# A change to a kernel

A Trainium2 kernel in raw Bass. Each change is traced through the code before it is run; then its result is given, and at the end why.

## The inputs

From the reference program:

~~~python
D_MODEL = 1024
BATCH = 1
SEQ = 512
DEPTH = 2
DEC_BATCH = 8
DEC_SEQ = 1
PAST_LEN = 2048
PAGE_SIZE = 128
PLE_DIM = 256
N_MIXERS = 2
N_A = (DEPTH + 1) // 2
N_B = DEPTH // 2
EPS = 1e-6
ML_HEADS = 4
ML_DV = D_MODEL // ML_HEADS
ML_DK = ML_DV // 2
ML_CHUNK = 64
ML_HK = ML_HEADS * ML_DK
ML_IN = 2 * ML_HK + 2 * D_MODEL + 2 * ML_HEADS
FORGET_BIAS = 3.0
SW_HEADS = 16
SW_KV_HEADS = 4
SW_HD = D_MODEL // SW_HEADS
SW_GROUP = SW_HEADS // SW_KV_HEADS
WINDOW = 128
SW_BLOCK = WINDOW
SW_IN = (SW_HEADS + 2 * SW_KV_HEADS) * SW_HD
ROPE_THETA = 10000.0
D_FF = 2816
CONV_W = 3
kernel_name = "hybrid_mlstm_swa_convffn_decode_step"
_drawn_inputs = setup_inputs
def setup_inputs(seed: int = 0) -> dict:
    key = jax.random.key(seed)
    ks = iter(jax.random.split(key, 32))
    def nrm(shape, scale=1.0):
        return jax.random.normal(next(ks), shape, jnp.float32) * scale
    nbuf = min(WINDOW, PAST_LEN)
    D = D_MODEL
    return {
        "x_prompt": nrm((BATCH, SEQ, D)),
        "x_sample": nrm((DEC_BATCH, DEC_SEQ, D)),
        "p_prompt": nrm((DEPTH, BATCH, SEQ, PLE_DIM)),
        "p_sample": nrm((DEPTH, DEC_BATCH, DEC_SEQ, PLE_DIM)),
        "state_mlstm_C": nrm((N_A, DEC_BATCH, ML_HEADS, ML_DK, ML_DV)),
        "state_mlstm_n": nrm((N_A, DEC_BATCH, ML_HEADS, ML_DK)),
        "state_mlstm_m": nrm((N_A, DEC_BATCH, ML_HEADS)),
        "cache_swa_k": nrm((N_B, DEC_BATCH, nbuf, SW_KV_HEADS, SW_HD)),
        "cache_swa_v": nrm((N_B, DEC_BATCH, nbuf, SW_KV_HEADS, SW_HD)),
        "state_conv": nrm((DEPTH, DEC_BATCH, CONV_W - 1, 2 * D_FF)),
        "g_pre_mix": 1.0 + nrm((DEPTH, D), 0.02),
        "g_post_mix": 1.0 + nrm((DEPTH, D), 0.02),
        "g_pre_ffn": 1.0 + nrm((DEPTH, D), 0.02),
        "g_post_ffn": 1.0 + nrm((DEPTH, D), 0.02),
        "g_ple": 1.0 + nrm((DEPTH, D), 0.02),
        "ml_w_in": nrm((N_A, D, ML_IN), D ** -0.5),
        "ml_b_gate": nrm((N_A, 2 * ML_HEADS), 0.1) + jnp.repeat(jnp.array([0.0, FORGET_BIAS], jnp.float32), ML_HEADS),
        "ml_w_out": nrm((N_A, D, D), D ** -0.5),
        "sw_w_in": nrm((N_B, D, SW_IN), D ** -0.5),
        "sw_sinks": nrm((N_B, SW_HEADS), 0.5),
        "sw_w_out": nrm((N_B, SW_HEADS * SW_HD, D), (SW_HEADS * SW_HD) ** -0.5),
        "ffn_w_up": nrm((DEPTH, D, 2 * D_FF), D ** -0.5),
        "ffn_conv_w": nrm((DEPTH, CONV_W, 2 * D_FF), CONV_W ** -0.5),
        "ffn_conv_b": nrm((DEPTH, 2 * D_FF), 0.02),
        "ffn_w_down": nrm((DEPTH, D_FF, D), D_FF ** -0.5),
        "ple_w_proj": nrm((DEPTH, PLE_DIM, D), PLE_DIM ** -0.5),
        "ple_w_gate": nrm((DEPTH, D, D), D ** -0.5),
    }
def setup_inputs(seed=0):
    import zlib
    import numpy as np
    out = dict(_drawn_inputs(seed))
    spreads = {}
    factors = {'g_post_ffn': 3.377, 'g_ple': 200.0, 'sw_sinks': 8.0}
    for name, (base, spread) in spreads.items():
        noise = np.random.default_rng([zlib.crc32(name.encode()), seed]).standard_normal(out[name].shape)
        drawn = base * np.exp(spread * noise) if base else spread * noise
        out[name] = __import__('jax').numpy.asarray(drawn.astype(out[name].dtype))
    for name, factor in factors.items():
        out[name] = (out[name] * factor).astype(out[name].dtype)
    return out
~~~

## The kernel

This version passes the check below. Parts that the changes do not touch are left out, as marked.

~~~python
from contextlib import ExitStack
import concourse.bass as bass
from concourse import mybir
F32 = mybir.dt.float32
F32R = mybir.dt.float32r
BF16 = mybir.dt.bfloat16
ALU = mybir.AluOpType
ACT = mybir.ActivationFunctionType
AXX = mybir.AxisListType.X
P = 128
D = 1024
KT = D // P
SEQ, DEC = 512, 8
T = SEQ + DEC
HT = T // 2
NL = 2
EPS = 1e-6
NH, DV = 4, 256
DK_SCALE = float(P) ** -0.5
NB = SEQ // P
HD = 64
# ... lines 22 to 24 left out
PAST, WINDOW, THETA = 2048, 128, 10000.0
# ... lines 26 to 31 left out
NEG = -1.0e30
# ... lines 33 to 38 stand in the diff
          ("qkv", 12, KT), ("sout", KT, KT),
          ("up1", UP, KT), ("down1", 2 * KT, DKH), ("pw1", 2, KT), ("ple1", KT, KT)]
ORDER = [name for name, _, _ in STAGES]
COUNT = {name: n for name, n, _ in STAGES}
DEPTHK = {name: k for name, _, k in STAGES}
CHUNK0, SLOT, USED, BEFORE = {}, {}, {}, {}
NRING, NEXTRA = 3, 5
FIRST, BESIDE = 7, 5
LASTQ = COUNT["qkv"] - 1
# ... lines 48 to 52 left out
    CHUNK0[_s] = _c
# ... lines 54 to 64 left out
        SLOT[_c], BEFORE[_c] = _slot, _last.get(_slot)
# ... lines 66 to 68 left out
READ0, YREAD0, ACC0, SUM, MA0 = {}, {}, {}, {}, {}
_r = _y = _a = _n = _m = 0
for _s in ORDER:
    READ0[_s], YREAD0[_s], ACC0[_s], MA0[_s] = _r, _y, _a, _m
# ... lines 73 to 85 left out
XSET = {"kv": 0, "mout": KT, "up0": 2 * KT, "ple0": 4 * KT, "qkv": 6 * KT, "sout": 7 * KT, "up1": 7 * KT + 4 * NB + 1,
        "ple1": 9 * KT + 4 * NB + 1}
# ... lines 88 to 93 left out
G_PRE_MIX, G_POST_MIX, G_PRE_FFN, G_POST_FFN, G_PLE = range(5)
# ... lines 95 to 99 left out
SSTEP = 40
STACK = 64 + DEC
STOK = 32 * (NH - 1) + DEC
class Chain:
    def __init__(self, eng, sem):
        self.eng, self.sem, self.n = eng, sem, 0
    def did(self, ins):
        ins.then_inc(self.sem, 1)
        self.n += 1
    def link(self, ins):
        self.did(ins)
        self.eng.wait_ge(self.sem, self.n)
def build(nc, g):
    with ExitStack() as ctx:
        def at(name, shape, offset, dt=F32):
            return nc.alloc_sbuf_tensor_at(name, shape, dt, offset=offset)
        def size(shape, width=4):
            n = width
            for s in shape[1:]:
                n *= s
            return (n + 31) // 32 * 32
# ... lines 121 to 128 left out
        def sem(name):
            return ctx.enter_context(nc.semaphore(name))
        def psum(name, shape):
            return ctx.enter_context(nc.psum_tensor(name, shape, F32))
        sb = Region((nc.sbuf_base + 31) // 32 * 32)
        h = sb("h", [P, KT, T])
        xH_at = sb.top
        xH = sb("xH", [P, KT, T], F32R)
        xL_at = sb.top
        xL = sb("xL", [P, KT, T], F32R)
        blocks = [KMAX] * NRING + [KT] * NEXTRA
        wH, wL, raw = [], [], []
# ... lines 141 to 150 left out
        rotated = at("rotated", [P, 2, T], sb.top)
        sq = sb("sq", [P, 2, T])
        acc = sb("acc", [P, T])
        rstd = sb("rstd", [P, T])
# ... lines 155 to 161 stand in the diff
        taps = sb("taps", [P, 2, 4])
        sst = sb("sst", [P, 8])
# ... lines 164 to 201 left out
        vtoks = at("vtoks", [DEC, NH, DV], ml.top + size([P, NH, P]))
        prob_end = ml.top + size([P, 2, 1280])
# ... lines 204 to 212 stand in the diff
        qmask = ml("qmask", [P, 2, NH, DEC])
        stok = at("stok", [STOK, DV], ml.top)
        kst = ml("kst", [STACK, NH, P], F32R)
# ... lines 216 to 255 left out
        qk = sw("qk", [P, 2 + KT, T])
        pairs = qk[:, 2:2 + KT, :].rearrange("p (g i) t -> p g (i t)", i=2)
        queries = pairs[:, :, 0:2 * SEQ]
        sample_pairs = pairs[:, :, 2 * SEQ:2 * T]
        assert sw.top >= em.top
        vc_at = extra_at + (NEXTRA - 1) * 2 * KT * P * 4
        kc = sw("kc", [P, DEC, 2, WINDOW + 1])
# ... lines 263 to 275 left out
        sp = u[:, 0, 2:3 + WINDOW]
# ... lines 277 to 280 left out
        sums = psum("sums", [P, 2, 512])
        side = psum("side", [P, 2, 512])
        s_const, s_x, s_gain, s_gb = sem("const_in"), sem("x_in"), sem("gain_in"), sem("gate_bias_in")
        s_raw = [sem(f"weights_in{k}") for k in range(NRING + NEXTRA)]
# ... lines 285 to 291 stand in the diff
        s_psum, s_psumr = sem("pre_squares_by_group"), sem("pre_squares_by_group_read")
        s_raw0, s_high0, s_low0 = sem("first_weights_in"), sem("first_weights_high"), sem("first_weights_low")
        s_mm, s_read = sem("chunk_done"), sem("tile_read")
        s_eps, s_h = sem("eps_set"), sem("embedding_added")
        s_xh, s_xr, s_sq, s_squ = sem("x_high"), sem("x_ready"), sem("squared"), sem("squares_summed")
        s_acc, s_ss, s_root, s_rootp = sem("acc_done"), sem("sum_ready"), sem("root_ready"), sem("pre_root_ready")
# ... lines 298 to 303 left out
        s_zero, s_stok, s_st_t = sem("stacks_zero"), sem("num_rows"), sem("num_turned")
# ... lines 305 to 324 left out
        s_made, s_cache = sem("band_made"), sem("caches_in")
        s_swc, s_qz, s_rot, s_rotr, s_swk, s_rope = (sem("window_in"), sem("qpad_zero"), sem("rotated"),
                                                    sem("rot_read"), sem("consts_rounded"), sem("rope_done"))
        s_vt, s_vtr, s_qp, s_sps, s_sz, s_se = (sem("v_turned"), sem("v_turn_read"), sem("qpad_ready"),
# ... lines 329 to 334 stand in the diff
            sem("soft_read_act"), sem("soft_read_dve"), sem("pv_done"))
# ... lines 336 to 347 left out
        def bank(stage, c):
            if stage[:2] == "up":
                return side if c == 2 else tile[c % 2 if c < SPLIT else (c + 1) % 2]
            if stage[:4] == "down":
                return tile[(c + 1) % 2]
            if stage[:3] == "ple":
                return side if c == 2 else tile[(c + 1) % 2 if c < SPLIT else c % 2]
            if stage == "kv":
                return (tile[0], tile[1], side, sums)[c] if c < SPLIT + 1 else tile[c % 2]
            if stage == "qkv" and c == 0:
                return side
            return tile[c % 2]
# ... lines 360 to 376 left out
        def sample_columns():
# ... lines 378 to 385 stand in the diff
        def both_on_act(gi):
# ... lines 387 to 399 stand in the diff
            sp.dma_start(raw[0][:, KT // 2 * P:KT * P], g.weights["kv"][0, :, KT // 2 * P:KT * P]).then_inc(s_raw[0], 16)
            sp.dma_start(h[:, 3:5, :], g.x[:, 3:5, :]).then_inc(s_x_mid, 16)
            sp.dma_start(h[:, 5:KT, :], g.x[:, 5:KT, :]).then_inc(s_x_rest, 16)
            sp.dma_start(raw[1][:, 0:KT * P], g.weights["kv"][1]).then_inc(s_raw[1], 16)
            def load(stage, k):
# ... lines 405 to 414 left out
                if stage == "mout" and k == NRING + 3:
                    sp.wait_ge(s_cps, 16)
                if stage == "mout" and k == NRING + 4:
                    sp.wait_ge(s_afin, NH + 1)
                    sp.wait_ge(s_out, 16 * 5)
                if stage[:3] == "ple" and k == 1:
                    sp.wait_ge(s_mm, CHUNK0["pw" + stage[3]])
                if stage == "sout" and k == NRING:
# ... lines 423 to 429 stand in the diff
                    load(stage, k)
                    if stage == "kv" and k == 2:
                        sp.dma_start(const[:, 0:C_CAUSAL], g.const[:, 0:C_CAUSAL]).then_inc(s_const, 16)
                        sp.dma_start(const[:, C_CAUSAL:], g.const[:, C_CAUSAL:]).then_inc(s_const_rest, 16)
            for k0, k1 in ((0, 4), (4, 6), (6, 7)):
                sp.wait_ge(s_h, KT + k1)
# ... lines 436 to 442 left out
        def band_and_sinks(pool):
# ... lines 444 to 463 left out
            for dst, src in ((kc[:, :, :, 0:WINDOW], g.kc_in), (vc[:], g.vc_in)):
                pool.dma_start(dst, src).then_inc(s_cache, 16)
# ... lines 466 to 469 left out
            clear_between(soft_early)
# ... lines 471 to 476 stand in the diff
            mm.then_inc(s_swk, 1)
# ... lines 478 to 495 left out
        def diagonal(eng, n):
            eng.tensor_tensor(cg[:, 0:SEQ].rearrange("p (b t) -> p b t", b=NB), causal.unsqueeze(1).to_broadcast([P, NB, P]),
                              mspread[n].rearrange("p (b t) -> p b t", b=NB), ALU.subtract).then_inc(s_diag, 1)
        def gated_low(eng, k):
            eng.tensor_tensor(xL[:, k, :], o_tile(k), xH[:, k, :].bitcast(F32), ALU.subtract).then_inc(s_xr, 1)
        @block.gpsimd
# ... lines 502 to 511 stand in the diff
            for b in range(2):
# ... lines 513 to 567 left out
            for layer in range(NL):
# ... lines 569 to 580 left out
                if layer == 0:
                    pool.wait_ge(s_mm, CHUNK0["ple0"] + 1 + NEXTRA)
                    nc.gpsimd.memset(qpad[:], 0.0).then_inc(s_qz, 1)
                    for dst, src in ((sinks[:], g.sinks), (cos_t[:], g.cos_t), (sin_t[:], g.sin_t)):
# ... lines 585 to 591 stand in the diff
                    pool.dma_start(g.k_s, kc[:, :, :, 1:WINDOW + 1]).then_inc(s_out, 16)
                    pool.wait_ge(s_vtr, 3)
                    pool.dma_start(g.v_s[WINDOW - 1], vnew[:]).then_inc(s_out, 16)
                    stored += 4
# ... lines 596 to 598 left out
        def _(act):
            chain = Chain(act, s_act)
            def high(stage, k):
                c = CHUNK0[stage] + k
                j, n = SLOT[c], depth(c) * P
                act.wait_ge(s_raw[j], 16 * USED[c])
                nc.scalar.activation(wH[j][:, 0:n], raw[j][:, 0:n], ACT.Copy).then_inc(s_high, 1)
# ... lines 606 to 624 left out
            def y_unit(stage, y, c, q):
                if stage[:4] == "down":
                    if q == 0:
                        act.wait_ge(s_ma, MA0[stage] + 1)
                    else:
                        act.wait_ge(s_mm, CHUNK0[stage] + COUNT[stage])
                    src, k, acc0 = bank(stage, c)[:, q, 0:HT], c, ACC0[stage] + 1
                else:
                    if q == 0:
# ... lines 634 to 640 stand in the diff
                nc.scalar.activation(sq[:, k % 2, tokens(q)], src, ACT.Square).then_inc(s_yr, 1)
            def first_high(half):
# ... lines 643 to 648 stand in the diff
            for k in range(KT):
# ... lines 650 to 667 left out
            nc.scalar.activation(gpart[:], side[:, 0, 0:HT], ACT.Copy).then_inc(s_gpart, 1)
            high("kv", 3)
            act.wait_ge(s_squ, KT)
            nc.scalar.activation(halves(rstd[:]), sums[:, :, 0:HT], ACT.Sqrt, bias=eps[:, 0:1],
# ... lines 672 to 681 stand in the diff
            nc.scalar.activation(srow[:], srow[:], ACT.Exp).then_inc(s_rexp, 1)
# ... lines 683 to 694 left out
            def turn_read(i):
                act.wait_ge(s_turn, i + 1)
                nc.scalar.activation(turned_to(i)[0], side[:, 1, :].rearrange("p (b c) -> p b c", b=NB),
                                     ACT.Copy).then_inc(s_tra, 1)
# ... lines 699 to 898 left out
            def rotate_part(t, i):
                half = HD // 2
                return nc.scalar.activation(rotated[half * i:half * i + half, t % 2, :],
                                            u[half * (i ^ 1):half * (i ^ 1) + half, t % 2, 0:T], ACT.Copy)
# ... lines 903 to 913 left out
            def turn_read(gi):
                act.wait_ge(s_tu, 2 * gi + (2 if both_on_act(gi) else 1))
                if gi >= 2:
                    act.wait_ge(s_pv, gi - 1)
                n = slice(turned(gi), 3 * P)
                if both_on_act(gi):
                    step = nc.scalar.activation(softT_of(gi)[:, :, n], side[:, :, n], ACT.Copy)
                else:
                    step = nc.scalar.activation(softT_of(gi)[:, 0, n], side[:, 0, n], ACT.Copy)
# ... lines 923 to 929 stand in the diff
                nc.scalar.activation(sp, tile[1][:, 1, 0:WINDOW + 1], ACT.Exp, bias=sst[:, 1:2],
# ... lines 931 to 937 stand in the diff
# ... lines 938 to 953 left out
            for gi in range(BESIDE, groups):
                if gi + 1 < groups:
# ... lines 956 to 969 stand in the diff
            sample_exps()
            feed_forward(1, "sout", y_sw, x_high_samples)
        @block.tensor
        def _(pe):
# ... lines 974 to 982 left out
            def half_product(c, w, x, k, q, out, first, last):
                wh, wl = (t[SLOT[c]][:, w * P:w * P + P] for t in (wH, wL))
                nc.tensor.matmul(out, wh, x[0][:, k, tokens(q)], start=first, stop=False)
                nc.tensor.matmul(out, wh, x[1][:, k, tokens(q)], start=False, stop=False)
                return nc.tensor.matmul(out, wl, x[0][:, k, tokens(q)], start=False, stop=last)
            def weights_ready(c):
                pe.wait_ge(s_low, c + 1)
# ... lines 990 to 1034 left out
            X = (xH, xL)
            def gate_parts(k):
                for q in range(2):
                    j = 2 * (k % 2) + q
# ... lines 1039 to 1058 stand in the diff
                for k in range(k0, k1):
                    if c == 0:
                        pe.wait_ge(s_xr, k + 1)
# ... lines 1062 to 1078 stand in the diff
                for k in range(KT):
# ... lines 1080 to 1087 left out
            for q in range(2):
                mm = nc.tensor.matmul(sums[:, q, 0:HT], ones, acc[:, tokens(q)], start=True, stop=True)
            mm.then_inc(s_squ, KT)
# ... lines 1091 to 1103 stand in the diff
            def turn_tile(i):
# ... lines 1105 to 1226 left out
            def first_units(stage):
                for k0, k1 in ((0, 4), (4, 6), (6, KT)):
                    for c in range(2):
                        if k0 == 0 and c == 1:
                            turn_numerators(NH - 1)
# ... lines 1232 to 1238 stand in the diff
                for k0 in range(KT):
                    if stage == "mout" and q == 0 and k0 < 2:
# ... lines 1241 to 1243 left out
                    c, n = CHUNK0[stage] + k0, KT * q + k0
                    if q == 0:
# ... lines 1246 to 1253 stand in the diff
                        if n == 0 and stage == "sout":
# ... lines 1255 to 1261 stand in the diff
                    if q == 0:
                        between(k0)
# ... lines 1264 to 1435 left out
            def turn(gi):
                if gi >= 1:
                    pe.wait_ge(s_tua, gi)
                    pe.wait_ge(s_tud, min(gi, BOTH))
                if gi == 0:
                    pe.wait_ge(s_swk, 1)
                if gi == BESIDE:
                    pe.wait_ge(s_swk, 2)
                soft = soft_of(gi)
                for half in range(2):
                    pe.wait_ge(s_norm, 2 * gi + half + 1)
                    earlier, later = soft[:, 2 * half, :], soft[:, 2 * half + 1, :]
                    nc.tensor.transpose(side[:, half, 2 * P:3 * P], later[:, P:2 * P], ident)
                    if gi % 4 == 0:
                        mm = nc.tensor.transpose(side[:, half, P:2 * P], earlier[:, P:2 * P], ident)
                    else:
                        nc.tensor.transpose(side[:, half, 0:P], earlier[:, 1:1 + P], ident)
                        nc.tensor.matmul(side[:, half, P:2 * P], later[:, 0:P], ident, is_transpose=True,
                                         start=True, stop=False, skip_group_check=True)
                        mm = nc.tensor.matmul(side[:, half, P:2 * P], earlier[:, 1 + P:1 + 2 * P], ident, is_transpose=True,
                                              start=False, stop=True, skip_group_check=True)
                    mm.then_inc(s_tu, 1)
            def weigh(gi):
# ... lines 1459 to 1470 stand in the diff
                                     start=True, stop=n == 0, skip_group_check=True)
# ... lines 1472 to 1478 left out
                if n > 0:
                    for half in range(2):
                        mm = nc.tensor.matmul(outs[half][1], vst[upper, n - 1, heads[half]],
                                              softT_of(gi)[upper, half, P:2 * P],
                                              start=False, stop=True, skip_group_check=True)
                mm.then_inc(s_pv, 1)
            def sample_scores(c0, c1):
                pe.wait_ge(s_qp, 1)
                pe.wait_ge(s_soft, 4 * NB - 1)
                for c in range(c0, c1):
                    t, j = divmod(c, 4)
                    b, G = 2 * j + t // 2, t % 2
                    mm = nc.tensor.matmul(tile[1][32 * j:32 * j + 32, 1, 0:WINDOW + 1], sample_block(b, G), kc[:, b, G, :],
# ... lines 1492 to 1530 left out
            for c in range(2, COUNT["qkv"]):
                g = c - FIRST
                def attend(k):
                    if g > 0 and k == 0:
                        turn(g - 1)
                    if g >= 0 and k == 1:
# ... lines 1537 to 1544 stand in the diff
                    pe.wait_ge(s_soft, g)
# ... lines 1546 to 1554 stand in the diff
                if gi == groups - 2:
# ... lines 1556 to 1558 left out
                turn(gi)
                if gi > BESIDE:
# ... lines 1561 to 1571 stand in the diff
        def _(dve):
            chain = Chain(dve, s_dve)
            def low(stage, k):
                c = CHUNK0[stage] + k
                j, n = SLOT[c], depth(c) * P
                dve.wait_ge(s_high, c + 1)
                nc.vector.tensor_tensor(wL[j][:, 0:n], raw[j][:, 0:n], wH[j][:, 0:n].bitcast(F32),
                                        ALU.subtract).then_inc(s_low, 1)
# ... lines 1580 to 1621 left out
            def add_unit(stage, c, q):
                dve.wait_ge(s_yr, YREAD0[stage] + KT * q + c + 1)
                dve.wait_ge(s_acc, ACC0[stage] + 1 + (KT - 1) * q + c)
                nc.vector.tensor_tensor(acc[:, tokens(q)], acc[:, tokens(q)], sq[:, c % 2, tokens(q)], ALU.add
                                        ).then_inc(s_acc, 1)
            def clear_acc():
                nc.vector.memset(acc[:], 0.0).then_inc(s_acc, 1)
            def first_low(half):
                dve.wait_ge(s_high if half else s_high0, 1)
                part = slice(half * KT // 2 * P, (half + 1) * KT // 2 * P)
# ... lines 1632 to 1638 stand in the diff
                                    ).then_inc(s_wg, 1)
# ... lines 1640 to 1680 left out
            def shift_rows():
# ... lines 1682 to 1687 left out
                chain.did(nc.vector.tensor_tensor(srow[:, 1, :], ig[:, SEQ:T], mout[:, 1:], ALU.subtract))
                nc.vector.tensor_scalar(srow[:, 2, :], mout[:, 1:], -1.0, None, ALU.mult).then_inc(s_rows, 1)
# ... lines 1690 to 1697 stand in the diff
# ... lines 1698 to 1713 left out
            def turn_read(i):
                dve.wait_ge(s_turn, i + 1)
                if i % 2 == 0:
                    nc.vector.tensor_copy(turned_to(i)[0], side[:, 0, :].rearrange("p (b c) -> p b c", b=NB)
                                          ).then_inc(s_trd, 1)
                if i % 4 == 3:
                    dst = (ktoks, vtoks, vtoks)[i // 4][:].rearrange("b n d -> b (n d)")
                    c = (i // 8) * 512
                    nc.vector.tensor_copy(dst[:, c:c + 512], sums[0:DEC, 0, :]).then_inc(s_tsr, 1)
# ... lines 1723 to 2047 left out
            feed_forward(0, "mout", y_ml, lambda c: None)
# ... lines 2049 to 2055 stand in the diff
                nc.vector.tensor_tensor(cv[:], rotated[:, t % 2, :], sin_t[:], ALU.mult).then_inc(s_rotr, 1)
            def rope_sum(t):
                dve.wait_ge(s_rotr, t - 1)
                if t < 4:
                    last = nc.vector.tensor_tensor(qk[:, t - 2, :], cg[:], cv[:], ALU.add)
# ... lines 2061 to 2071 left out
            def turned_values():
                for i in range(2):
                    dve.wait_ge(s_vt, i + 1)
                    nc.vector.tensor_copy(vst[:, :, i * P:i * P + P], side[:, i, :].rearrange("p (b c) -> p b c", b=NB)
# ... lines 2076 to 2094 stand in the diff
                dve.wait_ge(s_sps, 1)
                chain.link(nc.vector.tensor_reduce(sst[:, 0:1], tile[1][:, 1, 0:WINDOW + 1], AXX, ALU.max, negate=True))
                chain.link(nc.vector.tensor_tensor(sst[:, 1:2], sst[:, 0:1], nsink, ALU.min))
                nc.vector.tensor_tensor(sst[:, 2:3], sst[:, 1:2], nsink, ALU.subtract).then_inc(s_sz, 1)
# ... lines 2099 to 2138 left out
            def normalise(gi):
                k = gi % 2
                lo = first_key(gi)
                dve.wait_ge(s_soft, gi + 1)
                chain.link(nc.vector.reciprocal(sm[:, k, 1, :], sm[:, k, 1, :]))
                for c in range(4):
                    at0 = HD if c % 2 else 1 if gi % 4 else 0
                    keys = soft_of(gi)[:, c, at0 + lo:at0 + 3 * HD]
                    step = nc.vector.tensor_scalar(keys, keys, sm[:, k, 1, c:c + 1], None, ALU.mult)
                    if c % 2:
                        step.then_inc(s_norm, 1)
            def turn_read(gi):
                dve.wait_ge(s_tu, 2 * gi + 2)
                if gi >= 2:
                    dve.wait_ge(s_pv, gi - 1)
                n = slice(turned(gi), 3 * P)
                nc.vector.tensor_copy(softT_of(gi)[:, 1, n], side[:, 1, n]).then_inc(s_tud, 1)
# ... lines 2156 to 2173 stand in the diff
            for c in range(COUNT["qkv"]):
# ... lines 2175 to 2178 left out
                if 0 < c < COUNT["qkv"] - 1:
                    low(*ahead("qkv", c + 2))
# ... lines 2181 to 2189 stand in the diff
                if 2 <= c < LASTQ:
                    rope(c)
# ... lines 2192 to 2203 stand in the diff
                    att_low(gi - 2)
                if gi == 7:
# ... lines 2206 to 2216 stand in the diff
            feed_forward(1, "sout", y_sw, sample_steps)
# ... lines 2218 to 2238 left out
    half = HD // 2
# ... lines 2240 to 2244 left out
def kernel(**inputs):
# ... lines 2246 to 2252 left out
    both = lambda x, y: _features(np, np.concatenate([x, y], axis=0))
    hk = NH * P
    gates = 2 * hk + 2 * D + np.arange(2 * NH)
    kv = seq(hk, NH) + seq(2 * hk, KT)
# ... lines 2257 to 2259 left out
    qkv = seq((NQ + NKV) * HD, 2) + seq(NQ * HD, 2) + list(qcols.reshape(KT, P))
    w_in, w_sw = a["ml_w_in"][0], a["sw_w_in"][0]
    data = {
        "w_kv": _weight_chunks(np, w_in, kv), "w_qo": _weight_chunks(np, w_in, qo),
        "w_mout": _weight_chunks(np, a["ml_w_out"][0], seq(0, KT)),
        "w_qkv": _weight_chunks(np, w_sw, qkv),
        "w_sout": _weight_chunks(np, a["sw_w_out"][0][qcols], seq(0, KT)),
    }
    updown = [c for i in range(FT) for c in (P * i + run, FT * P + P * i + run)]
    for layer in range(NL):
# ... lines 2270 to 2275 left out
        data[f"w_pw{layer}"] = np.ascontiguousarray(
# ... lines 2277 to 2291 stand in the diff
    data["c_in"] = np.ascontiguousarray(a["state_mlstm_C"][0].transpose(0, 2, 1, 3))
# ... lines 2293 to 2310 left out
    outs = {"y": (P, KT, T), "c_p": (P, NH, DV + 1), "m_all": (NH, 1 + DEC), "k_p": (P, 2, WINDOW),
            "v_p": (P, 2, WINDOW), "newrows": (NL, P, UP, 2 + DEC), "conv_old": (NL, P, UP, DEC),
            "c_s": (DEC, P, NH, DV), "n_s": (P, NH, DEC), "k_s": (P, DEC, 2, WINDOW),
            "v_s": (WINDOW, DEC, NKV * HD)}
# ... lines 2315 to 2336 left out
    return tuple(np.ascontiguousarray(x) for x in outputs)
~~~

## The check

Each version is built for the chip and then run in the instruction-level simulator with its race detector on. The run must end, and the outputs must be finite and agree with the reference within bounds. A version can fail by a data race, a semaphore race, a deadlock, NaN or inf, wrong values, a read of memory that it has not written, or a refusal by the build. The simulator fills memory that was never written with NaN and refuses most reads of bytes that still belong to an earlier tile.

## Change 1, to the kernel above

~~~diff
--- before.py
+++ after.py
@@ -33,6 +33,7 @@
 GATE2 = 32
 GROWS = GATE2 + NH
 GIN = KT * 2 * NH
+NGAIN = NL * 5 * KT
 SPLIT = 3
 STAGES = [("kv", 12, KT), ("qo", 12, KT), ("mout", KT, KT),
           ("up0", UP, KT), ("down0", 2 * KT, DKH), ("pw0", 2, KT), ("ple0", KT, KT),
@@ -155,7 +156,9 @@
         convw = sb("convw", [P, UP, 4])
         prev = sb("prev", [P, UP, CW - 1, DEC])
         newrows = sb("newrows", [P, UP, 2 + DEC])
-        gains = sb("gains", [P, NL, 5, KT])
+        front = sb("front", [P, NGAIN + GIN + 2 * GROWS])
+        gains = front[:, 0:NGAIN].rearrange("p (l n k) -> p l n k", l=NL, n=5)
+        gatein = front[:, NGAIN:]
         const = sb("const", [P, C_ALL])
         eps = sb("eps", [P, 1])
         touch = sb("touch", [P, 1])
@@ -204,9 +207,8 @@
         prob = ml("prob", [P, 2, SEQ + 3 * P])
         inter = prob[:, :, SEQ:]
         prob_at = prob_end - size([P, 2, 1280])
-        gatein = at("gatein", [P, GIN + 2 * GROWS], prob_at)
-        wg = at("wg", [P, KT, 32], prob_at + size([P, GIN + 2 * GROWS]))
-        gpart = at("gpart", [P, HT], prob_at + size([P, GIN + 2 * GROWS]) + size([P, KT, 32]))
+        wg = at("wg", [P, KT, 32], prob_at)
+        gpart = at("gpart", [P, HT], prob_at + size([P, KT, 32]))
         state2 = ml("state2", [P, DV + 1])
         ml.top = prob_end
         vmask = ml("vmask", [STACK, 2, NH, DV], F32R)
@@ -285,7 +287,7 @@
         s_high, s_low = sem("weights_high"), sem("weights_low")
         s_x_tile = [sem(f"x_tile_in{k}") for k in range(2)]
         s_x_mid, s_const_rest = sem("x_middle_in"), sem("const_rest_in")
-        s_gatein, s_wg0, s_wg, s_gpart, s_gsum, s_gread = (sem("gate_weights_in"), sem("gate_weights_zero"),
+        s_wg0, s_wg, s_gpart, s_gsum, s_gread = (sem("gate_weights_zero"),
                                                           sem("gate_weights_ready"), sem("gate_parts_read"),
                                                           sem("gate_rows"), sem("gate_rows_read"))
         s_part, s_partr = sem("squares_by_group"), sem("squares_by_group_read")
@@ -329,6 +331,7 @@
                                                sem("sample_scores"), sem("sample_shift"), sem("sample_exp"))
         s_spn, s_spt, s_sptr, s_spv, s_satt = (sem("sample_soft"), sem("sample_turned"), sem("sample_turn_read"),
                                               sem("sample_pv"), sem("sample_att"))
+        s_rotl = sem("last_rotated")
         s_spz, s_spw, s_sprow = sem("sample_soft_zero"), sem("sample_pv_rows"), sem("sample_pv_rows_read")
         s_z, s_soft, s_norm, s_tu, s_tua, s_tud, s_pv = (
             sem("shift_ready"), sem("soft_exp"), sem("soft_ready"), sem("soft_turned"),
@@ -378,8 +381,10 @@
             return qpad[:, NQ:].rearrange("p (c m) -> p c m", m=SSTEP)
         def score_tile(gi):
             return tile[gi % 2 if gi < BESIDE else (gi + 1) % 2]
-        def weighed():
-            return sums[:, :, 0:P].rearrange("p e (c t) -> p c e t", c=2)
+        def weigh_bank(gi):
+            return tile[0] if gi == 4 * NB - 1 else sums
+        def weighed(gi):
+            return weigh_bank(gi)[:, :, 0:P].rearrange("p e (c t) -> p c e t", c=2)
         def att_part(x, gi):
             gp, n = divmod(gi, 4)
             return x[:, 2 * gp:2 * gp + 2, n * P:n * P + P].rearrange("p c (e t) -> p c e t", e=2)
@@ -387,13 +392,12 @@
             return gi >= BOTH
         def turned(gi):
             return P if gi % 4 == 0 else 0
-        def unit_bank(c, q):
-            n = (KT * q + c) % 4
+        def unit_bank(stage, c, q):
+            n = (KT * q + c + (2 if stage == "sout" else 0)) % 4
             return tile[n // 2][:, n % 2, 0:HT]
-        first_weights = g.weights["kv"][0, :, 0:KT // 2 * P]
+        first_weights, front_in = g.weights["kv"][0, :, 0:KT // 2 * P], g.front
         @block.sync
         def _(sp):
-            sp.dma_start(gains[:], g.gains).then_inc(s_gain, 16)
             sp.dma_start(h[:, 0, :], g.x[:, 0, :]).then_inc(s_x, 16)
             sp.dma_start(h[:, 1, :], g.x[:, 1, :]).then_inc(s_x_tile[0], 16)
             sp.dma_start(h[:, 2, :], g.x[:, 2, :]).then_inc(s_x_tile[1], 16)
@@ -423,7 +427,7 @@
                     sp.wait_ge(s_pv, 4 * NB)
                     sp.wait_ge(s_out, 16 * STORED_L0)
                 if stage == "sout" and k == KT - 1:
-                    sp.wait_ge(s_spv, 1)
+                    sp.wait_ge(s_spw, 1)
                 sp.dma_start(raw[SLOT[c]][:, 0:DEPTHK[stage] * P], g.weights[stage][k]).then_inc(s_raw[SLOT[c]], 16)
             for stage in ORDER:
                 for k in range(2 if stage == "kv" else 0, COUNT[stage]):
@@ -471,6 +475,23 @@
             assert made.n == MADE
             pool.wait_ge(s_mm, CHUNK0["qkv"] + COUNT["qkv"])
             clear_between(soft_late)
+            pool.wait_ge(s_read, READ0["qkv"] + LASTQ + 1)
+            pool.wait_ge(s_rotr, LASTQ - 3)
+            half = HD // 2
+            for i in range(4):
+                pool.dma_start(rotated[half * i:half * i + half, LASTQ % 2, :],
+                               u[half * (i ^ 1):half * (i ^ 1) + half, LASTQ % 2, 0:T]).then_inc(s_rotl, 16)
+        def sample_queries(pool):
+            pool.wait_ge(s_cache, 16 * 2)
+            nc.gpsimd.tensor_copy(kc[:, :, :, WINDOW], qk[:, 0:2, SEQ:T].rearrange("p g b -> p b g"))
+            by_sample = sample_columns().rearrange("p (b g) m -> p b g m", g=2)
+            for G in range(2):
+                for half in range(2):
+                    r = slice(HD * half, HD * half + HD)
+                    last = nc.gpsimd.tensor_copy(
+                        by_sample[r, :, G, half * 4:half * 4 + 4].rearrange("p b (g i) -> p b g i", i=2),
+                        sample_pairs[r, 2 * G:2 * G + 2, :].rearrange("p g (i b) -> p b g i", i=2))
+            last.then_inc(s_qp, 1)
         def clear_between(soft):
             for e, column in enumerate((3 * HD + 1, 0)):
                 mm = nc.gpsimd.memset(soft[:].rearrange("p k (i e) t -> p (k i) e t", e=2)[:, :, e, column:column + HD], 0.0)
@@ -502,10 +523,10 @@
         def _(pool):
             nc.gpsimd.memset(wg[:], 0.0).then_inc(s_wg0, 1)
             nc.gpsimd.memset(eps[:], EPS).then_inc(s_eps, 1)
-            pool.dma_start(gatein[:], g.gate_in).then_inc(s_gatein, 16)
             nc.gpsimd.memset(kst[:].bitcast(F32), 0.0).then_inc(s_zero, 1)
             nc.gpsimd.memset(vst3[:].bitcast(F32), 0.0).then_inc(s_zero, 1)
             nc.gpsimd.memset(vtok[:, :, :, DV:DV + 1], 1.0).then_inc(s_zero, 1)
+            pool.wait_ge(s_raw[1], 16)
             pool.dma_start(gbias[0:GATE2 + NH, :], g.gate_bias).then_inc(s_gb, 16)
             pool.dma_start(minit[:], g.m_in).then_inc(s_st, 16)
             pool.dma_start(nst[:], g.n_in).then_inc(s_st, 16)
@@ -585,7 +606,10 @@
                         pool.dma_start(dst, src).then_inc(s_swc, 16)
                     band_and_sinks(pool)
                     pool.wait_ge(s_rope, 2 + KT)
+                    pool.wait_ge(s_qz, 1)
+                    sample_queries(pool)
                     nc.gpsimd.memset(spad, 0.0).then_inc(s_spz, 1)
+                    nc.gpsimd.memset(acc[:], 0.0).then_inc(s_acc, 1)
                     pool.dma_start(g.k_p, qk[:, 0:2, SEQ - WINDOW:SEQ]).then_inc(s_out, 16)
                     pool.dma_start(g.v_p, vs[:, :, SEQ - WINDOW:SEQ]).then_inc(s_out, 16)
                     pool.wait_ge(s_qp, 1)
@@ -634,7 +658,7 @@
                         act.wait_ge(s_ma, MA0[stage] + c + 1)
                     else:
                         act.wait_ge(s_mm, CHUNK0[stage] + c + 1)
-                    src, k, acc0 = unit_bank(c, q), c, ACC0[stage] + 1 + (KT - 1) * q
+                    src, k, acc0 = unit_bank(stage, c, q), c, ACC0[stage] + 1 + (KT - 1) * q
                 nc.scalar.activation(y[:, k, tokens(q)], src, ACT.Copy)
                 if k >= 2:
                     act.wait_ge(s_acc, acc0 + k - 1)
@@ -643,6 +667,7 @@
                 act.wait_ge(s_raw[0] if half else s_raw0, 16)
                 part = slice(half * KT // 2 * P, (half + 1) * KT // 2 * P)
                 nc.scalar.activation(wH[0][:, part], raw[0][:, part], ACT.Copy).then_inc(s_high if half else s_high0, 1)
+            act.dma_start(front[:], front_in).then_inc(s_gain, 16)
             act.dma_start(raw[0][:, 0:KT // 2 * P], first_weights).then_inc(s_raw0, 16)
             load_sqrt()
             act.wait_ge(s_gain, 16)
@@ -672,10 +697,11 @@
                                  scale=1.0 / (32 * D)).then_inc(s_root, 1)
             for c in range(COUNT["kv"]):
                 if c == 0:
+                    high("kv", 4)
                     act.wait_ge(s_nabs, 1)
                     chain.link(nc.scalar.activation(u[0:NH, 1, 0:T], u[0:NH, 1, 0:T], ACT.Exp))
                     nc.scalar.activation(u[0:NH, 1, 0:T], u[0:NH, 1, 0:T], ACT.Ln, bias=1.0).then_inc(s_ln, 1)
-                if c >= 2:
+                if c >= 3:
                     high(*ahead("kv", c + 2))
             act.wait_ge(s_rows, 1)
             nc.scalar.activation(erow, brow[:], ACT.Exp, scale=-1.0).then_inc(s_rexp, 1)
@@ -923,7 +949,7 @@
                 step.then_inc(s_tua, 1)
             def att_high(gi):
                 act.wait_ge(s_pv, gi + 1)
-                nc.scalar.activation(att_part(xH, gi), weighed(), ACT.Copy).then_inc(s_xh, 1)
+                nc.scalar.activation(att_part(xH, gi), weighed(gi), ACT.Copy).then_inc(s_xh, 1)
             groups = 4 * NB
             def sample_exps():
                 act.wait_ge(s_sz, 1)
@@ -931,7 +957,7 @@
                                      accum_out=sst[:, 3:4]).then_inc(s_se, 1)
                 nc.scalar.activation(sst[:, 4:5], sst[:, 2:3], ACT.Exp).then_inc(s_se, 1)
             def x_high_samples(c):
-                if c == 4:
+                if c == 5:
                     act.wait_ge(s_satt, 1)
                     nc.scalar.activation(xH[:, :, SEQ:T], att[:, :, SEQ:T], ACT.Copy).then_inc(s_xh, 1)
             for c in range(COUNT["qkv"]):
@@ -956,14 +982,6 @@
                     exps(gi + 1)
                 turn_read(gi)
                 att_high(gi - 1)
-                if gi == 5:
-                    act.wait_ge(s_read, READ0["qkv"] + LASTQ + 1)
-                    act.wait_ge(s_rotr, LASTQ - 3)
-                    rotate_part(LASTQ, 0)
-                    rotate_part(LASTQ, 1)
-                if gi == 6:
-                    rotate_part(LASTQ, 2)
-                    rotate_part(LASTQ, 3).then_inc(s_rot, 1)
                 if gi == 8:
                     high("sout", 2)
             att_high(groups - 1)
@@ -1039,20 +1057,24 @@
                     mm = nc.tensor.matmul(side[32 * j:32 * j + 32, 0, 0:HT], wg[:, k, :], h[:, k, tokens(q)],
                                           start=(k < 2), stop=(k >= KT - 2), skip_group_check=True)
                 return mm
-            def first_pair():
-                wh, wl = ([t[SLOT[0]][:, k * P:k * P + P] for k in range(2)] for t in (wH, wL))
-                out = bank("kv", 0)
-                pe.wait_ge(s_high0, 1)
+            def first_pair(c):
+                wh, wl = ([t[SLOT[c]][:, k * P:k * P + P] for k in range(2)] for t in (wH, wL))
+                out = bank("kv", c)
                 for k in range(2):
-                    pe.wait_ge(s_xh, k + 1)
+                    if c == 0:
+                        pe.wait_ge(s_xh, k + 1)
                     for q in range(2):
                         nc.tensor.matmul(out[:, q, 0:HT], wh[k], xH[:, k, tokens(q)], start=k == 0, stop=False)
                 for k in range(2):
-                    pe.wait_ge(s_xr, k + 1)
+                    if c == 0:
+                        pe.wait_ge(s_xr, k + 1)
                     for q in range(2):
                         nc.tensor.matmul(out[:, q, 0:HT], wh[k], xL[:, k, tokens(q)], start=False, stop=False)
                     if k == 0:
-                        pe.wait_ge(s_low0, 1)
+                        if c == 0:
+                            pe.wait_ge(s_low0, 1)
+                        else:
+                            weights_ready(c)
                     for q in range(2):
                         nc.tensor.matmul(out[:, q, 0:HT], wl[k], xH[:, k, tokens(q)], start=False, stop=False)
             def first_chunk(c, k0, k1):
@@ -1062,17 +1084,23 @@
                     mm = product(c, k, X, k, bank("kv", c), k == 0, k == KT - 1)
                 if k1 == KT:
                     mm.then_inc(s_mm, 1)
+            pe.wait_ge(s_zero, 1)
+            for _ in range(12):
+                nc.tensor.matmul(side[:, 1, 0:HT], kst[:, 0, :], kst[:].rearrange("r n m -> r (n m)")[:, 0:HT],
+                                 start=True, stop=True)
             pe.wait_ge(s_wg, 1)
             pe.wait_ge(s_x, 16)
             gate_parts(0)
             pe.wait_ge(s_x_tile[0], 16)
             gate_parts(1)
-            first_pair()
+            pe.wait_ge(s_high0, 1)
+            first_pair(0)
             first_chunk(0, 2, KT // 2)
             weights_ready(0)
             first_chunk(0, KT // 2, KT)
-            weights_ready(1)
-            first_chunk(1, 0, KT // 2)
+            pe.wait_ge(s_high, 2)
+            first_pair(1)
+            first_chunk(1, 2, KT // 2)
             pe.wait_ge(s_const, 16)
             pe.wait_ge(s_sq, KT)
             for q in range(2):
@@ -1091,13 +1119,13 @@
             first_chunk(1, 6, KT)
             weights_ready(2)
             pe.wait_ge(s_gpart, 1)
-            first_chunk(2, 0, KT // 2)
+            first_chunk(2, 0, 1)
             pe.wait_ge(s_root, 1)
             for q in range(2):
                 mm = nc.tensor.matmul(sums[0:GROWS, q, 0:HT], gatein[:, GIN + q * GROWS:GIN + (q + 1) * GROWS], gpart[:],
                                       start=True, stop=True)
             mm.then_inc(s_gsum, 1)
-            first_chunk(2, KT // 2, KT)
+            first_chunk(2, 1, KT)
             for c in range(SPLIT, COUNT["kv"]):
                 free_after("kv", c)
                 chunk("kv", c, X)
@@ -1232,7 +1260,7 @@
                         weights_ready(CHUNK0[stage] + c)
                         for k in range(k0, k1):
                             pe.wait_ge(s_xr, XSET[stage] + k + 1)
-                            mm = half_product(CHUNK0[stage] + c, k, X, k, 0, unit_bank(c, 0), k == 0, k == KT - 1)
+                            mm = half_product(CHUNK0[stage] + c, k, X, k, 0, unit_bank(stage, c, 0), k == 0, k == KT - 1)
                         if k1 == KT:
                             mm.then_inc(s_ma, 1)
             def mixer_units(stage, q, between):
@@ -1246,8 +1274,10 @@
                         weights_ready(c)
                     if n >= 4:
                         pe.wait_ge(s_yr, YREAD0[stage] + n - 3)
-                    if n == 3 and stage == "sout":
+                    if n == 1 and stage == "sout":
                         pe.wait_ge(s_se, 1)
+                    if n == 2 and stage == "sout":
+                        pe.wait_ge(s_xr, XSET[stage] + 4 * NB)
                     for k in range(KT):
                         if n == 0 and stage == "mout":
                             pe.wait_ge(s_xr, XSET[stage] + k + 1)
@@ -1255,7 +1285,7 @@
                             pe.wait_ge(s_xr, XSET[stage] + 4 * (k // 2) + 4)
                         if n == KT and k == 0 and stage == "sout":
                             pe.wait_ge(s_xr, XSET[stage] + 4 * NB + 1)
-                        mm = half_product(c, k, X, k, q, unit_bank(k0, q), k == 0, k == KT - 1)
+                        mm = half_product(c, k, X, k, q, unit_bank(stage, k0, q), k == 0, k == KT - 1)
                         if q == 1:
                             between(k0, k)
                     mm.then_inc(s_mm if q else s_ma, 1)
@@ -1459,12 +1489,12 @@
                 gp, n = divmod(gi, 4)
                 pe.wait_ge(s_tua, gi + 1)
                 pe.wait_ge(s_tud, min(gi + 1, BOTH))
-                if gi >= 1:
+                if 1 <= gi < 4 * NB - 1:
                     pe.wait_ge(s_xr, XSET["sout"] + gi)
                 if gi == 0:
                     pe.wait_ge(s_vtr, 3)
                 heads = [slice((2 * (gp // 2) + half) * HD, (2 * (gp // 2) + half + 1) * HD) for half in range(2)]
-                outs = [[sums[HD * half:HD * half + HD, e, 0:P] for e in range(2)] for half in range(2)]
+                outs = [[weigh_bank(gi)[HD * half:HD * half + HD, e, 0:P] for e in range(2)] for half in range(2)]
                 lower, upper = slice(0, HD), slice(HD, P)
                 for half in range(2):
                     nc.tensor.matmul(outs[half][1], vst[:, n, heads[half]], softT_of(gi)[:, half, 2 * P:3 * P],
@@ -1537,8 +1567,10 @@
                         window_scores(g)
                     if g > 0 and k == 4:
                         weigh(g - 1)
+                    if c == LASTQ and k == KT - 3:
+                        window_scores(BESIDE)
                     if c == LASTQ and k == KT - 2:
-                        window_scores(BESIDE)
+                        turn(BESIDE - 1)
                 if c > 2:
                     free_after("qkv", c)
                 if g > 0:
@@ -1546,9 +1578,8 @@
                 chunk("qkv", c, (pxH, pxL), between=attend)
                 if c == 2:
                     turn_values()
-            turn(BESIDE - 1)
+            weigh(BESIDE - 1)
             window_scores(BESIDE + 1)
-            weigh(BESIDE - 1)
             for gi in range(BESIDE, groups):
                 if gi + 2 < groups:
                     window_scores(gi + 2)
@@ -1561,11 +1592,11 @@
                     weigh(gi - 1)
             weigh(groups - 1)
             def samples_beside(c):
-                if c == 1:
+                if c == 2:
                     sample_turn()
-                if c == 2:
+                if c == 3:
                     sample_weigh()
-                if c == 3:
+                if c == 4:
                     sample_weighed_turn()
             feed_forward(1, "sout", samples_beside)
         @block.vector
@@ -1632,7 +1663,6 @@
                 nc.vector.tensor_tensor(wL[0][:, part], raw[0][:, part], wH[0][:, part].bitcast(F32), ALU.subtract
                                         ).then_inc(s_low if half else s_low0, 1)
             dve.wait_ge(s_gain, 16)
-            dve.wait_ge(s_gatein, 16)
             dve.wait_ge(s_wg0, 1)
             nc.vector.tensor_tensor(wg[:, :, 0:2 * NH], gatein[:, 0:GIN].rearrange("p (k m) -> p k m", k=KT),
                                     gains[:, 0, G_PRE_MIX, :].unsqueeze(2).to_broadcast([P, KT, 2 * NH]), ALU.mult
@@ -1690,8 +1720,9 @@
             for c in range(COUNT["kv"]):
                 if c == 0:
                     kv_gates()
+                    low("kv", 4)
                 scaled_read("kv", c, kvq[:, c, :])
-                if c > 1:
+                if c > 2:
                     low(*ahead("kv", c + 2))
                 if c == 1:
                     running_gates()
@@ -2049,7 +2080,10 @@
             dve.wait_ge(s_swc, 16 * 3)
             chain.link(nc.vector.tensor_scalar(sst[:, 7:8], sinks[:, NQ // 2:NQ // 2 + 1], -1.0, None, ALU.mult))
             def rope_products(t):
-                dve.wait_ge(s_rot, t - 1)
+                if t < LASTQ:
+                    dve.wait_ge(s_rot, t - 1)
+                else:
+                    dve.wait_ge(s_rotl, 16 * 4)
                 if t > 2:
                     dve.wait_ge(s_rope, t - 2)
                 nc.vector.tensor_tensor(cg[:], u[:, t % 2, 0:T], cos_t[:], ALU.mult)
@@ -2076,19 +2110,6 @@
                                           ).then_inc(s_vtr, 1)
                 dve.wait_ge(s_vt, 3)
                 nc.vector.tensor_copy(vnew[:], sums[0:DEC, 0, 0:2 * P]).then_inc(s_vtr, 1)
-            def sample_queries():
-                dve.wait_ge(s_rope, 2 + KT)
-                dve.wait_ge(s_qz, 1)
-                dve.wait_ge(s_cache, 16 * 2)
-                nc.vector.tensor_copy(kc[:, :, :, WINDOW], qk[:, 0:2, SEQ:T].rearrange("p g b -> p b g"))
-                by_sample = sample_columns().rearrange("p (b g) m -> p b g m", g=2)
-                for G in range(2):
-                    for half in range(2):
-                        r = slice(HD * half, HD * half + HD)
-                        last = nc.vector.tensor_copy(
-                            by_sample[r, :, G, half * 4:half * 4 + 4].rearrange("p b (g i) -> p b g i", i=2),
-                            sample_pairs[r, 2 * G:2 * G + 2, :].rearrange("p g (i b) -> p b g i", i=2))
-                last.then_inc(s_qp, 1)
             nsink = sst[:, 7:8]
             c4 = cv[:, 0:P].rearrange("p (b g e) -> p b g e", b=DEC, g=2)
             def sample_shift():
@@ -2156,18 +2177,18 @@
             groups = 4 * NB
             def att_low(gi):
                 dve.wait_ge(s_xh, XSET["sout"] + gi + 1)
-                nc.vector.tensor_tensor(att_part(xL, gi), weighed(), att_part(xH, gi).bitcast(F32), ALU.subtract
+                nc.vector.tensor_tensor(att_part(xL, gi), weighed(gi), att_part(xH, gi).bitcast(F32), ALU.subtract
                                         ).then_inc(s_xr, 1)
             def sample_steps(c):
                 if c == 0:
                     sample_normalise()
-                if c == 2:
+                if c == 3:
                     sample_turn_read()
-                if c == 3:
+                if c == 4:
                     sample_rows_read()
-                if c == 4:
+                if c == 5:
                     sample_attention()
-                if c == 5:
+                if c == 6:
                     dve.wait_ge(s_xh, XSET["sout"] + 4 * NB + 1)
                     nc.vector.tensor_tensor(xL[:, :, SEQ:T], att[:, :, SEQ:T], xH[:, :, SEQ:T].bitcast(F32), ALU.subtract
                                             ).then_inc(s_xr, 1)
@@ -2181,9 +2202,9 @@
                 if c == 2:
                     turned_values()
                 g = c + 1 - FIRST
-                if 1 < g <= BESIDE:
+                if 1 < g < BESIDE:
                     att_low(g - 2)
-                if 0 < g <= BESIDE:
+                if 0 < g < BESIDE:
                     turn_read(g - 1)
                 if 0 <= g < BESIDE:
                     shift(g)
@@ -2192,12 +2213,16 @@
                 if 0 <= g < BESIDE:
                     normalise(g)
                 if c == LASTQ - 1:
-                    low("sout", 1)
+                    att_low(BESIDE - 2)
                     shift(BESIDE)
+                    turn_read(BESIDE - 1)
             for gi in range(BESIDE, groups):
+                if gi == BESIDE:
+                    normalise(gi)
                 if gi + 1 < groups:
                     shift(gi + 1)
-                normalise(gi)
+                if gi > BESIDE:
+                    normalise(gi)
                 if BESIDE < gi <= BOTH:
                     turn_read(gi - 1)
                 if gi > BESIDE:
@@ -2206,11 +2231,9 @@
                     rope_products(LASTQ)
                 if gi == 8:
                     rope_sum(LASTQ)
-                if gi == 9:
-                    sample_queries()
                 if gi == groups - 1:
-                    clear_acc()
                     sample_shift()
+                    low("sout", 1)
             att_low(groups - 2)
             att_low(groups - 1)
             low("sout", 2)
@@ -2277,15 +2300,13 @@
             pw.reshape(2, 4, P, EKT * P).transpose(0, 2, 1, 3).reshape(2, P, 4 * EKT * P))
     data["x"] = both(a["x_prompt"][0], a["x_sample"][:, 0])
     data["p"] = np.stack([both(a["p_prompt"][i, 0], a["p_sample"][i, :, 0]) for i in range(NL)])
-    data["gains"] = np.ascontiguousarray(np.stack(
-        [a[n] for n in ("g_pre_mix", "g_post_mix", "g_pre_ffn", "g_post_ffn", "g_ple")], axis=1
-    ).reshape(NL, 5, KT, P).transpose(3, 0, 1, 2))
+    gains = np.stack([a[n] for n in ("g_pre_mix", "g_post_mix", "g_pre_ffn", "g_post_ffn", "g_ple")], axis=1)
     pick = np.zeros((P, 2, GROWS), np.float32)
     for j in range(4):
         for r in range(2 * NH):
             pick[32 * j + r, j % 2, r if r < NH else GATE2 + r - NH] = 1.0
-    data["gate_in"] = np.ascontiguousarray(np.concatenate(
-        [w_in[:, gates].reshape(KT, P, 2 * NH).transpose(1, 0, 2).reshape(P, GIN), pick.reshape(P, 2 * GROWS)], axis=1))
+    data["front"] = np.ascontiguousarray(np.concatenate(
+        [gains.reshape(NL * 5 * KT, P).T, w_in[:, gates].reshape(KT, P, 2 * NH).transpose(1, 0, 2).reshape(P, GIN), pick.reshape(P, 2 * GROWS)], axis=1))
     gb = np.zeros((GATE2 + NH, 1), np.float32)
     gb[0:NH, 0], gb[GATE2:, 0] = a["ml_b_gate"][0, :NH], a["ml_b_gate"][0, NH:]
     data["gate_bias"] = gb
~~~

### Trace

1. The hunks, in diff order:
- `NGAIN` = 80. `front` [128, 80+64+72] holds `gains` and `gatein`; `wg` and `gpart` move down to `prob_at`.
- `s_gatein` goes; `s_rotl` comes.
- `weigh_bank(15)` = `tile[0]`; `unit_bank` shifts by 2 for "sout".
- SP: gains DMA removed; the "sout" k=7 load waits on `s_spw`.
- Pool: four rotation DMAs, `sample_queries`, a wait on `s_raw[1]`, the `acc` memset.
- ACT: `front` DMA; `high("kv",4)` earlier; samples at c==5; last `rotate_part` calls removed.
- PE: 12 warm-up matmuls, `first_pair(c)`, gate sum earlier, "sout" waits, `weigh`, order around group 5, sample steps one later.
- DVE: `low("kv",4)`, wait on `s_rotl`, reordered group steps, `clear_acc` removed, `low("sout",1)` later.
- Host: `data["front"]`.

2. Is `front` read before it lands? One DMA raises `s_gain` to 16, and ACT and DVE both keep `wait_ge(s_gain, 16)`. PE reads `gatein` after `s_wg`, which DVE raises behind that wait. The host concatenates gains (l n k), gate weights and `pick`, which matches the slices. The `sb` region grows by 136×4 = 544 bytes; its total cannot be formed from the printed lines.

3. Warm-up matmuls. `kst[:, 0, :]` is [72,128], the moving operand is [72,260], and the output is 128×260 fp32 in bank `side[:, 1]`. The `kst` memset carries the first `s_zero` increment, and `pe.wait_ge(s_zero, 1)` precedes the reads. The next writer of that bank, kv chunk 2, opens with `start` at k==0. The gate parts use `side[:, 0]`, another bank. The later writers of `kst` and its alias `stok` are left out.

4. `first_pair(1)`. `s_high` is 1 after `first_high(1)` and 2 after the high of chunk 1, so `wait_ge(s_high, 2)` covers `wh`. `weights_ready(1)` (`s_low` ≥ 2) comes before the first `wl` read. The x tiles were awaited for chunk 0. `start` is set only at k=0, once per bank q, and `first_chunk(1, 2, 4)` only accumulates.

5. kv weight counts. The highs run 3, 4, then c=3→5 up to c=11→13, each once and in order; the lows match. Can `high("kv",4)` overwrite a live slot? Its only guard is `s_raw[j]` ≥ `16 * USED[c]`, so slot reuse rests on `load`, whose general waits are left out. On DVE, `low("kv",4)` needs `s_high` ≥ 5, which ACT now gives before it waits on `s_nabs`, so this pair forms no cycle. Pool's `wait_ge(s_raw[1], 16)` is met by the first DMA into slot 1.

6. Rotation DMAs, t=11, slot 1. The source `u[.., 1, 0:T]` is covered by `s_read` ≥ `READ0["qkv"]`+12. `s_rotr` counts t−1, so 8 means that `rope_products(9)`, the last reader of `rotated[:, 1]`, is done. These are the two waits removed from ACT. The destinations are partitions 0-31, 32-63, 64-95 and 96-127, all disjoint. The Trainium skill, "DMA: Bandwidth & Descriptors", warns that a partial count on a shared semaphore says nothing about a single DMA; DVE waits for `16 * 4`, the full total. `sq` shares bytes with `rotated`, and its next writes, in "sout", follow `rope_sum(11)` through `s_xr`.

7. `sample_queries` on Pool. The removed block's waits on `s_rope` (10), `s_qz` and `s_cache` (32) all reappear. Every operand is in SBUF. The Trainium skill, "GPSIMD Engine Reference", says consecutive Pool instructions do not order the cores. No copy here reads what another wrote, and the `qpad` memset is fenced by `wait_ge(s_qz, 1)`. An instruction completes only when all eight cores have finished their share, each working in order, so `s_qp` on the last copy also covers the `kc[..., WINDOW]` write for PE and for the `k_s` DMA.

8. The `acc` memset moves to Pool. Can two engines' increments meet one `s_acc` wait? Earlier DVE increments precede `rope_sum(11)`, hence `s_rope` = 10. The first `add_unit` (c=0, q=0) waits for `ACC0`+1, which only Pool's increment can supply. The count stays one clear per stage. No printed attention line touches `acc`.

9. `weigh(15)` into `tile[0]`, without the `s_xr` wait. `score_tile(15)` = `tile[16 % 2]` = `tile[0]`. The chain is `s_tua` ≥ 16 ← `turn(15)` ← `s_norm` 32 ← `s_soft` ≥ 16, so the scores have been read. `att_low(15)` reads after `att_high(15)` through `s_xh`, while group 14 sits in `sums`.

10. "sout" banks, index (n+2)%4:
- n=0 → `tile[1][:,0]`, group 14's tile, freed by the chain of step 9.
- n=1 → `tile[1][:,1]`, the sample scores; `wait_ge(s_se, 1)` follows the Exp, which follows DVE's reduce through `s_sz`.
- n=2 and 3 → `tile[0]`, behind `s_xr` ≥ `XSET`+16, that is `att_low(15)`.
- n=4 up to 15 → reuse distance 4, guarded by `s_yr` ≥ `YREAD0`+n−3.
ACT and PE call the same `unit_bank(stage, …)`.

11. Order around group 5. PE chunk 11 (g=4) runs `turn(3)`, `window_scores(4)`, `weigh(3)`, `window_scores(5)` at k=5 and `turn(4)` at k=6. DVE at c=10 runs `att_low(2)`, `turn_read(3)`, `shift(4)`, `normalise(4)`, `att_low(3)`, `shift(5)`, `turn_read(4)`. `turn(4)` needs `s_norm` 10 and `s_tud` up to 4, both given before DVE blocks on `s_tu` ≥ 10. Then `weigh(4)` needs `att_low(3)` and `turn_read(4)`, also given. At gi=5, `normalise(5)` precedes `shift(6)`, and each group is normalised once. `shift(5)` now stands behind `att_low(3)`, which needs `att_high(3)`. ACT's order of `att_high(3)` and `exps(5)` is in lines 938-953, left out.

12. `low("sout",1)` moves to gi=15 and still precedes `low("sout",2)`, so `s_low` keeps its order. The sample steps shift together: PE at 2, 3, 4; DVE at 3, 4, 5, 6; ACT at 5. The ACT and DVE pairing keeps its offsets (5/5/6 against 4/4/5). The increments of `s_spw` and `s_spv`, which decide whether the k=7 load can overrun `vc`, are left out.

13. Weighing. No printed line gives a certain fault. The riskiest new access is PE's write of `tile[0]` in `weigh(15)` and then in unit n=2; `pe.wait_ge(s_tua, gi + 1)` and `pe.wait_ge(s_xr, XSET[stage] + 4 * NB)` close it. The open points, in the order they would be met, are space, a cycle at `shift(5)`, and the `s_spw` guard, all resting on unprinted lines. The version is expected to pass.

Verdict before the run: it passes the check (chance of passing: 64 in 100).

### Result

The version failed with a data race.

~~~text
RaceCondition: Serialization hazard (Pool instruction with Q7 core 4 reading SBUF partitions 64-79 then Pool instruction with Q7 core 0 reading SBUF partitions 64-79): the earlier instruction is Pool instruction #93 and engine Pool is only synchronized with Pool instructions through #88 when the current instruction issues; two Q7 cores both reading, or both writing, the same 16 SBUF partitions at the same time can corrupt data and hang the Pool engine (seen on trn2 hardware). Make the Pool engine wait for the earlier instruction's completion before it issues the current one.
Earlier instruction:
I-733 :  PL TensorCopy wait:S[caches_in]>=32 out=[dt.float32@kc_149_set+128:[[2064, 128], [129, 16]]] in=[dt.float32@qk_148_set+512:[[5200, 128], [1, 8], [520, 2]]] 
Current instruction:
I-735 :  PL TensorCopy out=[dt.float32@qpad_153_set+42004:[[656, 64], [80, 8], [1, 4]]] in=[dt.float32@qk_148_set+334864:[[5200, 64], [1, 8], [1040, 2], [8, 2]]] 
~~~

## Trying a fix

The message sets Pool TensorCopy I-733, instruction #93, whose Q7 core 4 reads partitions 64-79, against I-735, whose core 0 reads them; Pool is synchronized only through #88. I-733 is the `kc[:, :, :, WINDOW]` copy over 128 partitions. I-735 is the `by_sample` copy with `half` = 1, G = 0: its operand starts at partition 64, and cores are counted from there. Moving `sample_queries` to Pool set this off. Step 7 looked only for data passing between copies. The G = 1, `half` = 1 copy leaves the same slip before the `acc` memset over all partitions, and likely before the `spad` memset. A repair must supply a completion wait on each side of the half-1 copies; `s_qz` can carry one and `s_qp` the other, without a new semaphore.

~~~diff
--- before.py
+++ after.py
@@ -484,5 +484,6 @@
         def sample_queries(pool):
             pool.wait_ge(s_cache, 16 * 2)
-            nc.gpsimd.tensor_copy(kc[:, :, :, WINDOW], qk[:, 0:2, SEQ:T].rearrange("p g b -> p b g"))
+            nc.gpsimd.tensor_copy(kc[:, :, :, WINDOW], qk[:, 0:2, SEQ:T].rearrange("p g b -> p b g")).then_inc(s_qz, 1)
+            pool.wait_ge(s_qz, 2)
             by_sample = sample_columns().rearrange("p (b g) m -> p b g m", g=2)
             for G in range(2):
@@ -493,4 +494,5 @@
                         sample_pairs[r, 2 * G:2 * G + 2, :].rearrange("p g (i b) -> p b g i", i=2))
             last.then_inc(s_qp, 1)
+            pool.wait_ge(s_qp, 1)
         def clear_between(soft):
             for e, column in enumerate((3 * HD + 1, 0)):
~~~

`s_qz` reaches 2 only when the `kc` copy has completed, so core 0 no longer meets core 4 on partitions 64-79. The wait on `s_qp` does the same before the two memsets. Between the fences the half-0 and half-1 copies use the same cores on disjoint partitions. The second `s_qz` increment follows the printed wait for 1, and no count on `s_qp` changes. The remaining risk is a second fault that this one hid, in attention order or the "sout" banks. Chance of passing: 77 in 100.

The patched version passed the check.

The run confirms the two waits together, not either alone; the patched version was not run on a chip. The patch cures the fault and keeps the copies on Pool. It gives up overlap of the `kc` copy with the first `half` = 0 copy, which needed no wait. "must supply a completion wait on each side" is too strong: with the `half` = 1 copies first, one wait after them would do by the same rule, though that order was not run. The `spad` remark guesses at a left-out line.

## Why change 1 failed

A Pool instruction's Q7 cores are counted from its operand's start partition, and two cores may not both read, or both write, the same 16 partitions at once. The message states the second part and reports corruption and hangs seen on trn2 hardware. Before change 1 these copies ran on DVE, where no Q7 core takes part.

The trace in hindsight. Step 7 reached the place, cited the warning that Pool instructions do not order the cores, and closed on "No copy here reads what another wrote". That sentence is true, but it treats read-after-write as the hazard between cores, and the step never listed the partition range of each copy. The printed slices give 0-127, then 0-63, 64-127, 0-63, 64-127, with no wait between them; a start partition that changes between unsynchronized Pool copies called for an open suspicion.

The same step's claim that `s_qp` on the last copy "also covers the `kc[..., WINDOW]` write" is not tested by the patched version, where Pool waits for that write before it issues the other copies. Step 13's "No printed line gives a certain fault" is false: the copies that the message names are printed in `sample_queries`, with their slices and with no wait between them. The step named `tile[0]` as the riskiest access; neither that nor its open points (space, `shift(5)`, `s_spw`) showed a fault when the patched version passed.

To carry over. When compute instructions move to GpSimd, list the start partition and range of each operand. Where any two Pool compute instructions, adjacent or not (here I-733 and I-735), both read or both write the same partitions from different start partitions, check that the earlier one's completion is waited for before the later one issues.
